# A change to a kernel

A Trainium2 kernel in raw Bass. Each change is traced through the code before it is run; then its result is given, and at the end why.

## The inputs

From the reference program:

~~~python
D_MODEL = 1024
BATCH = 1
SEQ = 256
DEPTH = 1
HEAD_DIM = 64
BLK = 128
NEG_INF = -1e30
SWA_WINDOW = 128
A_Q_HEADS = 4
A_KV_HEADS = 2
A_GROUP = A_Q_HEADS // A_KV_HEADS
A_COLS = (A_Q_HEADS + 2 * A_KV_HEADS) * HEAD_DIM
DILATED_PAIRS = ((128, 1), (512, 4), (2048, 16))
B_N_GROUPS = len(DILATED_PAIRS)
B_HEADS_PER_GROUP = 4
B_HEADS = B_N_GROUPS * B_HEADS_PER_GROUP
B_COLS = 3 * B_HEADS * HEAD_DIM
SEQ_ALIGN = BLK * max(d for _, d in DILATED_PAIRS)
C_HEADS = 8
C_NOPE = 64
C_ROPE = 32
C_V = 64
Q_LORA = 256
KV_LORA = 128
ROPE_THETA = 10000.0
C_COLS = Q_LORA + KV_LORA + C_ROPE
N_IN = A_COLS + B_COLS + C_COLS
D_MIX = A_Q_HEADS * HEAD_DIM + B_HEADS_PER_GROUP * HEAD_DIM + C_HEADS * C_V
N_BUCKETS = 32
MAX_DISTANCE = 2048
N_BIAS_HEADS = A_Q_HEADS + B_HEADS
N_GROUPS = 4
EXPERTS_PER_GROUP = 8
N_EXPERTS = N_GROUPS * EXPERTS_PER_GROUP
TOP_K = 2
D_EXPERT = 256
ROW_BLK = 256
DEEPNORM_ALPHA = (2 * DEPTH) ** 0.25
DEEPNORM_BETA = (8 * DEPTH) ** -0.25
def setup_inputs(seed=0):
    out = dict(first_inputs(seed))
    for name, value in second_inputs(seed + 1).items():
        if name != "x":
            out[name + "_2"] = value
    return out
def setup_inputs(seed=0):
    import zlib
    import numpy as np
    out = dict(_drawn_inputs(seed))
    spreads = {}
    factors = {'sinks': 7.357,
     'rel_bias': 2.99,
     'mla_q_norm': 4.641,
     'b_route_group': 4.45,
     'gqa_q_norm_2': 8.0,
     'gqa_k_norm_2': 8.0,
     'mem_norm_2': 8.0,
     'diff_lambda_2': 2.882,
     'diff_subln_2': 8.0,
     'b_route_expert': 2.982}
    for name, (base, spread) in spreads.items():
        noise = np.random.default_rng([zlib.crc32(name.encode()), seed]).standard_normal(out[name].shape)
        drawn = base * np.exp(spread * noise) if base else spread * noise
        out[name] = __import__('jax').numpy.asarray(drawn.astype(out[name].dtype))
    for name, factor in factors.items():
        out[name] = (out[name] * factor).astype(out[name].dtype)
    return out
~~~

## The kernel

This version passes the check below. Parts that the changes do not touch are left out, as marked.

~~~python
import math
from contextlib import ExitStack
import numpy as np
import concourse.bass as bass
from concourse import mybir
F32 = mybir.dt.float32
BF16 = mybir.dt.bfloat16
F32R = mybir.dt.float32r
I32 = mybir.dt.int32
ALU = mybir.AluOpType
ACT = mybir.ActivationFunctionType
X = mybir.AxisListType.X
P = 128
T = 256
D = 1024
KC = D // P
COLS = 256
SLOT = KC * COLS
RING = 12
NEG = -1.0e30
LOW = -3.0e38
HD = 64
A_HEADS, B_HEADS, B_GROUPS, C_HEADS = 4, 4, 3, 8
DILATIONS = (1, 4, 16)
C_QK, C_NOPE, C_ROPE = 96, 64, 32
# ... lines 26 to 29 left out
BIAS_HEADS = A_HEADS + B_HEADS * B_GROUPS
VALS = 3 * P - 1
GROUPS, PER_GROUP = 4, 8
EXPERTS = GROUPS * PER_GROUP
# ... lines 34 to 41 left out
LAYERS = 2
D_HEADS, G_HEADS, M_HEADS = 6, 6, 4
TILES2 = 24
V_TILES = (6, 7, 8, 16)
GATE_TILES = (9, 10, 11, 17, 18, 19, 22, 23)
# ... lines 47 to 51 left out
_at = 0
# ... lines 53 to 56 left out
def constants():
# ... lines 58 to 67 left out
    own = inv[p % 16][:, None]
# ... lines 69 to 92 left out
    for g, dil in enumerate(DILATIONS):
        at = A_HEADS + g * B_HEADS
# ... lines 95 to 106 stand in the diff
for _l in range(LAYERS):
# ... lines 108 to 120 stand in the diff
             ("cq", 0, 0), ("cq", 0, 1), ("cq", 1, 0), ("cq", 1, 1), ("avn",)]
    jobs += [("ck", k) for k in range(4)] + [("cv", 0), ("cv", 1)] + [("cqt", k) for k in range(4)]
# ... lines 123 to 125 left out
        fill += [("tile1", 4 + 2 * g), ("tile1", 5 + 2 * g), ("tile1", 10 + 2 * g), ("tile1", 11 + 2 * g),
                 ("bv", g, 0), ("bv", g, 1)]
    steps = [("A", 0, h) for h in range(A_HEADS)] + [("C", 0, h) for h in range(C_HEADS)]
    for n, s in enumerate(steps):
        turns.append((fill[n * len(fill) // 12:(n + 1) * len(fill) // 12], s))
    of_b = [[("mt", 0), ("mt", 1)], [("mt", 2), ("mt", 3)], [("mk", 0, 0), ("mk", 0, 1)], [("mk", 1, 0), ("mk", 1, 1)]]
# ... lines 132 to 140 stand in the diff
        jobs = [("xt2", l, tt, half) for tt in range(2) for half in range(2)]
        for n in range(6):
            jobs.append(("tile2", l, n))
            if n >= 1:
                jobs.append(("swap", l, n - 1))
        jobs += [("tile2", l, 6), ("swap", l, 5), ("tile2", l, 7), ("vn", l, 6), ("tile2", l, 8), ("vn", l, 7),
                 ("tile2", l, 9), ("vn", l, 8)]
# ... lines 148 to 150 left out
        tiles = [15, 16, 12, 13, 14, 17, 18, 20, 19, 10, 22, 21, 11, 23]
# ... lines 152 to 160 left out
        for n, s in enumerate(steps):
            first = [job for job in later[n] if job[0] == "swap"]
            last = [job for job in later[n] if job[0] != "swap"]
# ... lines 164 to 171 stand in the diff
JOB = {job: n for n, job in enumerate(JOBS)}
BY_DVE = [job[0] in TAKEN_BY_DVE for job in JOBS]
def taken(n):
    return sum(BY_DVE[m] == BY_DVE[n] for m in range(n + 1))
STEPS = [s for _, s in TURNS if isinstance(s, tuple)]
STEP = {s: n for n, s in enumerate(STEPS)}
# ... lines 178 to 180 left out
    return sum(S_JOBS[s[0]] for s in STEPS[:step])
def t_first(step):
    return sum(T_JOBS[s[0]] for s in STEPS[:step])
def opens(step):
    return STEPS[step] in (("A", 0, 0), ("D", 0, 0), ("D", 1, 0))
S_OWNER = [n for n, s in enumerate(STEPS) for _ in range(S_JOBS[s[0]])]
def item_of(job):
# ... lines 188 to 197 stand in the diff
    if kind == "bv":
# ... lines 199 to 206 stand in the diff
        return [f"in{job[1]}_{job[2] // 2}"]
    if kind == "y2":
        return [f"out{job[1]}_{job[2]}"]
    return []
LAST_JOB = {}
for _n, _job in enumerate(JOBS):
# ... lines 213 to 244 stand in the diff
        def sb(name, shape, dt=F32):
# ... lines 246 to 252 stand in the diff
                nc.sbuf_tensor("x_low", [P, KC * T], F32R) as x_low, \
                nc.sbuf_tensor("mix_low", [P, KC * T], F32R) as mix_low:
            pass
        ring = sb("ring", [P, RING * SLOT])
# ... lines 257 to 260 left out
        tiles = sb("tiles", [P, TILES2 * T])
# ... lines 262 to 265 left out
        bias = sb("bias", [P, BIAS_HEADS * T])
        probs = sb("probs", [P, 2 * 1152])
        probsT = sb("probsT", [P, 4 * 512])
        vecs = sb("vecs", [P, 41])
        small = sb("small", [P, 256])
# ... lines 271 to 276 stand in the diff
            return psum[:, n, :]
# ... lines 278 to 280 left out
        ident, swap, headsum, before = c_("ident"), c_("swap"), c_("headsum"), c_("before")
        slots = ring[:, :].rearrange("p (s k n) -> p s k n", s=RING, k=KC)
        x2 = x_nat[:, :].rearrange("p (t d) -> p t d", t=2)
        x4 = x_nat[:, :].rearrange("p (t k q) -> p t k q", t=2, k=KC)
        xT3 = xT[:, :].rearrange("p (k t) -> p k t", k=KC)
        y_nat = tiles[:, 0:2048].rearrange("p (t d) -> p t d", t=2)
# ... lines 287 to 299 stand in the diff
        qc3 = q_c[:, :].rearrange("p (h t) -> p h t", h=C_HEADS)
        kc3 = k_c[:, :].rearrange("p (h t) -> p h t", h=C_HEADS)
# ... lines 302 to 310 left out
        c_qT = mixT[:, 832:832 + 512].rearrange("p (k t) -> p k t", k=2)
# ... lines 312 to 317 stand in the diff
        mem_k = v_c[:, :].rearrange("p (l n t) -> p l n t", l=LAYERS, n=2)
        mem_v = v_nat[:, 1024:2048].rearrange("p (l t n) -> p l t n", l=LAYERS, t=2)
# ... lines 320 to 377 left out
        chosen, gates, rank = rcol(64), rcol(64), rcol(64)
# ... lines 379 to 385 left out
        loaded = [sem(f"loaded{s}") for s in range(RING)]
# ... lines 387 to 389 left out
        p_ready = sem("p_ready")
        p_act, p_dve = sem("p_act"), sem("p_dve")
# ... lines 392 to 396 left out
        o_ready, o_out = sem("o_ready"), sem("o_out")
# ... lines 398 to 405 left out
        y_ready, y0_out, y1_out, summed = sem("y_ready"), sem("y0_out"), sem("y1_out"), sem("summed")
        more_in, more_down_in, more_used = sem("more_in"), sem("more_down_in"), sem("more_used")
        moe_done = sem("moe_done")
        x_scaled = sem("x_scaled")
        y_sum, y_rstd, x_done = sem("y_sum"), sem("y_rstd"), sem("x_done")
        lam_sum, lam_exp = sem("lam_sum"), sem("lam_exp")
# ... lines 412 to 417 stand in the diff
        stored = sem("stored")
        def rope_nth(l, n):
            order = [j[2] for j in JOBS if j[0] == "swap" and j[1] == l]
            return l * len(order) + order.index(n) + 1
        def silu_nth(l, n):
            order = [j[2] for j in JOBS if j[0] == "tile2" and j[1] == l and j[2] in GATE_TILES]
            return l * len(order) + order.index(n) + 1
        def hsq_nth(l, n):
            order = [j[2] for j in JOBS if j[0] == "hsq" and j[1] == l]
            return l * len(order) + order.index(n) + 1
# ... lines 428 to 436 stand in the diff
                    return w[:, a:b].rearrange("(k p) n -> p k n", p=P)
# ... lines 438 to 456 left out
# ... lines 457 to 482 stand in the diff
                        if k == 0:
# ... lines 484 to 491 stand in the diff
                    sp.dma_start(ring[:, k * SLOT:(k + 1) * SLOT],
                                 w.rearrange("o (p k) n -> p (o k n)", p=P)).then_inc(loaded[k], 16)
            def small_loads():
# ... lines 495 to 503 left out
                sp.dma_start(sink, ins["sinks"][0].partition_broadcast(P)).then_inc(small_in, 16)
                sp.dma_start(route_b[0:GROUPS, :], ins["b_route_group"].rearrange("o g -> g o")).then_inc(small_in, 16)
                sp.dma_start(route_b[GROUPS:GROUPS + EXPERTS, :],
                               ins["b_route_expert"].rearrange("o g e -> (g e) o")).then_inc(small_in, 16)
                sp.dma_start(lam_p, ins["diff_lambda_2"].rearrange("l a d -> (l a d)").partition_broadcast(P)
                               ).then_inc(small_in, 16)
# ... lines 510 to 523 stand in the diff
                    sp.wait_ge(bias_out, 16)
# ... lines 525 to 530 stand in the diff
# ... lines 531 to 550 left out
# ... lines 551 to 558 stand in the diff
                sp.wait_ge(x_done, 2 * LAYERS - 1 + tt)
# ... lines 560 to 562 left out
        def _(pool):
# ... lines 564 to 567 left out
            for n, name in enumerate(("ln2_g", "ln2_b")):
                pool.dma_start(ln_row[:, n, :], ins[name][0].partition_broadcast(P)).then_inc(ln2_in, 16)
# ... lines 570 to 572 left out
# ... lines 573 to 597 stand in the diff
                return mm
# ... lines 599 to 603 left out
            def run(job, j):
                kind = job[0]
                dst = bank(6 + j % 2)
                if j >= 2:
                    if BY_DVE[j - 2]:
# ... lines 609 to 616 stand in the diff
# ... lines 617 to 625 left out
                elif kind == "cnat":
                    from_act(("xt", 3))
                    tt = job[1]
# ... lines 629 to 638 stand in the diff
# ... lines 639 to 652 left out
# ... lines 653 to 673 stand in the diff
                    for m in range(2):
                        h = 2 * job[1] + m
                        for tt in range(2):
# ... lines 677 to 687 stand in the diff
# ... lines 688 to 697 left out
                elif kind == "x1t":
                    pe.wait_ge(ln_done, 2)
# ... lines 700 to 708 stand in the diff
                    n = GROUPS + EXPERTS
# ... lines 710 to 720 left out
                elif kind == "xt2":
                    l, tt, half = job[1:]
                    pe.wait_ge(x_scaled, 2 * l + tt + 1)
# ... lines 724 to 737 stand in the diff
# ... lines 738 to 741 left out
                    from_act(("tile2", l, n))
# ... lines 743 to 746 left out
                elif kind == "hso":
                    l, n = job[1:]
# ... lines 749 to 763 stand in the diff
                    owner = S_OWNER[n - 3]
                    if STEPS[owner][0] in "AB":
                        pe.wait_ge(maxed, owner + 1)
                    else:
                        pe.wait_ge(exped, owner + 1)
# ... lines 769 to 774 left out
                        from_act(("tile1", tile))
# ... lines 776 to 792 left out
                        from_act(("tile1", 10 + 2 * g + 1))
# ... lines 794 to 829 left out
                        from_act(("tile2", l, 20 + h // 2))
# ... lines 831 to 1015 left out
        def _(act):
# ... lines 1017 to 1036 left out
                elif kind == "tile1":
# ... lines 1038 to 1080 left out
                elif kind == "tile2":
# ... lines 1082 to 1107 left out
                act.wait_ge(p_act, taken(JOB[("tile2", l, n)]))
# ... lines 1109 to 1164 left out
            def start_layer(l, tt):
# ... lines 1166 to 1169 left out
                link(act.activation(xn2[:, tt, :], x2[:, tt, :], ACT.Square, accum_out=x_sq[:, tt:tt + 1]))
# ... lines 1171 to 1192 stand in the diff
                link(inverse_root(mem_rs, mem_sq))
# ... lines 1194 to 1211 left out
            def experts():
# ... lines 1213 to 1217 left out
                with act.If(some):
                    with act.Fori(0, ROUNDS - 1) as r:
                        with act.Fori(0, BUNCHES) as g:
                            flag = act.value_load(flags[0:1, bass.ds(r * BUNCHES + g, 1)], min_val=0, max_val=1)
# ... lines 1222 to 1228 stand in the diff
            j = step = drained = 0
            gates_due = []
            for jobs, what in TURNS:
                if what in STEP:
                    step = STEP[what]
# ... lines 1234 to 1239 stand in the diff
                        high(n)
# ... lines 1241 to 1249 stand in the diff
                        if job[0] == "y2" and job[2] == 3:
# ... lines 1251 to 1255 left out
                        if job[0] == "tile2" and job[2] == 9 and job[1] == 0:
# ... lines 1257 to 1265 left out
                    if job[0] == "tile2" and job[2] in GATE_TILES:
# ... lines 1267 to 1270 left out
                elif what is not None:
# ... lines 1272 to 1276 left out
                    if what[0] in "DG" and STEP[what] - STEP[("D", what[1], 0)] in (4, 6, 8):
                        n = (STEP[what] - STEP[("D", what[1], 0)]) // 2 - 2
                        act.wait_ge(o_out, step - 2)
                        act.activation(sq_tile(n), mix3[:, n, :], ACT.Square).then_inc(o_squared, 1)
# ... lines 1281 to 1290 stand in the diff
            chain = [0]
# ... lines 1292 to 1393 left out
                        dve.wait_ge(p_act, taken(JOB[("tile2", l, n)]))
# ... lines 1395 to 1612 left out
            def experts():
# ... lines 1614 to 1618 left out
                with dve.If(some):
                    with dve.Fori(0, ROUNDS - 1) as r:
                        with dve.Fori(0, BUNCHES) as g:
                            flag = dve.value_load(flags[0:1, bass.ds(r * BUNCHES + g, 1)], min_val=0, max_val=1)
# ... lines 1623 to 1629 stand in the diff
                    for half in range(2):
# ... lines 1631 to 1638 left out
# ... lines 1639 to 1652 stand in the diff
                dve.wait_ge(sigmoid, silu_nth(l, n))
# ... lines 1654 to 1678 left out
            for jobs, what in TURNS:
                if what in STEP:
# ... lines 1681 to 1692 left out
# ... lines 1693 to 1715 stand in the diff
# ... lines 1716 to 1718 left out
                    if job[:2] == ("y1", 3):
                        dve.wait_ge(p_dve, taken(j))
# ... lines 1721 to 1725 left out
                    if job[0] == "tile2" and job[2] in GATE_TILES:
                        gates_due.append(job[1:])
                    if job == ("tile2", 0, 9):
# ... lines 1729 to 1743 left out
                elif what is None and jobs == []:
                    if drained == 0:
                        norms(step)
                        outs(step - 1)
# ... lines 1748 to 1754 stand in the diff
# ... lines 1755 to 1772 left out
~~~

## The check

Each version is built for the chip and then run in the instruction-level simulator with its race detector on. The run must end, and the outputs must be finite and agree with the reference within bounds. A version can fail by a data race, a semaphore race, a deadlock, NaN or inf, wrong values, a read of memory that it has not written, or a refusal by the build. The simulator fills memory that was never written with NaN and refuses most reads of bytes that still belong to an earlier tile. The race detector takes semaphore waits and drains, with what follows from them, as order. Queue order serves between TensorE's matmuls and transposes, except in the row-tile case below; on another engine it does not order a compute instruction's write after an earlier compute instruction's read, whatever the distance. It also counts as data races, when nothing orders them, two engines on one PSUM bank and 32-partition quadrant, reads included; two matmuls from different row tiles of one tiling mode into one bank and quadrant; and two Pool instructions in which different Q7 cores both read or both write the same 16 partitions, the cores being counted from each operand's start partition. A wait on an engine's compute instruction covers its earlier compute instructions. Most reads of SBUF or PSUM bytes last written under another tensor's name are refused, padding included.

## Change 1, to the kernel above

~~~diff
--- before.py
+++ after.py
@@ -95,12 +95,10 @@
         seen[at:at + B_HEADS] = (dist >= 0) & (dist % dil == 0) & (dist // dil <= P)
     return {"const_table": np.ascontiguousarray(table, dtype=f), "const_bucket": of_bucket,
             "const_unseen": np.where(seen, 0.0, NEG).astype(f)}
-ITEMS = (["c_q", "c_kv", "w_uq", "w_ukv", "a_q", "a_kv"]
+ITEMS = (["c_q", "c_kv", "a_q", "a_kv"]
          + [f"b_{x}{g}" for g in range(B_GROUPS) for x in "qkv"]
-         + [f"w_out{s}" for s in range(4)] + ["router"]
-         + [f"mem_{x}{l}" for l in range(LAYERS) for x in "kv"])
+         + ["mem_k0", "mem_k1"] + [f"w_out{s}" for s in range(4)] + ["mem_v0", "mem_v1"])
 FIRST_EXPERT = len(ITEMS)
-assert FIRST_EXPERT % RING == 0
 ITEMS += [f"expert{e}{y}" for b in range(BUNCHES) for x in ("gu", "d")
           for e in range(AT_ONCE * b, AT_ONCE * (b + 1)) for y in (("g", "u") if x == "gu" else ("d",))]
 LOAD_ORDER2 = [0, 1, 2, 3, 4, 7, 8, 6, 9, 10, 5, 11]
@@ -108,13 +106,16 @@
     ITEMS += [f"in{_l}_{n}" for n in LOAD_ORDER2] + [f"out{_l}_{s}" for s in range(4)]
 ITEM = {name: n for n, name in enumerate(ITEMS)}
 FIRST2 = FIRST_EXPERT + RING * BUNCHES
-RING2 = 5
-PIECES = {"router": 1 + GROUPS, "a_q": A_HEADS}
+MIXERS_RING = 5
+PIECES = {"a_q": A_HEADS}
 def slot_of(n):
-    return n % RING if n < FIRST2 else (n - FIRST2) % RING2
+    if n < FIRST_EXPERT:
+        return n % MIXERS_RING
+    return (n - FIRST_EXPERT) % RING if n < FIRST2 else (n - FIRST2) % MIXERS_RING
 def all_loaded(n):
     return 16 * sum(PIECES.get(ITEMS[m], 1) for m in range(n + 1) if slot_of(m) == slot_of(n))
 TAKEN_BY_DVE = ("bias", "xt2", "y1", "logit", "logitT", "rank", "swap")
+Y_ORDER = ((0, 0), (0, 1), (1, 0), (1, 1), (2, 0), (3, 0), (2, 1), (3, 1))
 def schedule():
     turns = []
     jobs = [("xt", k) for k in range(4)] + [("cnat", 0), ("cnat", 1), ("bias",), ("vec",), ("tile1", 0), ("tile1", 1), ("tile1", 2), ("ct",), ("ckt",), ("tile1", 3),
@@ -132,9 +133,9 @@
     for h in range(B_HEADS):
         turns.append((of_b[h], ("B", 0, h)))
     turns += [([], None), ([], None)]
-    jobs = [("y1", s, tt) for tt in range(2) for s in range(4)]
-    jobs += [("mv", 0, 0), ("mv", 0, 1), ("mv", 1, 0)]
-    jobs += [("x1t", k) for k in range(4)] + [("logit",), ("logitT",), ("mv", 1, 1), ("rank",)]
+    jobs = [("y1", s, tt) for s, tt in Y_ORDER]
+    jobs += [("mv", 0, 0), ("mv", 0, 1), ("mv", 1, 0), ("mv", 1, 1)]
+    jobs += [("x1t", k) for k in range(4)] + [("logit",), ("logitT",), ("rank",)]
     turns.append((jobs, None))
     turns.append(([], "experts"))
     for l in range(LAYERS):
@@ -164,8 +165,7 @@
             tile = [("tile2", l, tiles[n])] if n < len(tiles) else []
             turns.append((first + tile + last, s))
         turns += [([], None), ([], None)]
-        turns.append(([("y2", l, s, tt) for s, tt in ((0, 0), (0, 1), (1, 0), (1, 1), (2, 0), (3, 0), (2, 1), (3, 1))],
-                      None))
+        turns.append(([("y2", l, s, tt) for s, tt in Y_ORDER], None))
     return turns
 TURNS = schedule()
 JOBS = [job for jobs, _ in TURNS for job in jobs]
@@ -188,10 +188,6 @@
     kind = job[0]
     if kind == "cnat":
         return ["c_q", "c_kv"]
-    if kind == "cq":
-        return ["w_uq"]
-    if kind in ("ck", "cv"):
-        return ["w_ukv"]
     if kind == "tile1":
         n = job[1]
         return ["a_q"] if n < 2 else ["a_kv"] if n < 4 else [f"b_q{(n - 4) // 2}"] if n < 10 else [f"b_k{(n - 10) // 2}"]
@@ -199,8 +195,6 @@
         return [f"b_v{job[1]}"]
     if kind == "y1":
         return [f"w_out{job[1]}"]
-    if kind == "logit":
-        return ["router"]
     if kind in ("mk", "mv"):
         return [f"mem_{kind[1]}{job[1]}"]
     if kind == "tile2":
@@ -213,32 +207,44 @@
     for _name in item_of(_job):
         LAST_JOB[_name] = _n
 UNITS = 6
-TILES_OF = [[job[2] for job in JOBS if job[0] == "tile2" and job[1] == l] for l in range(LAYERS)]
+OF_TILES, OF_ITEMS = ("tile1", "tile2"), ("bv", "y1", "y2")
 SPLITS = []
-for _l in range(LAYERS):
-    SPLITS += [("tile2", _l, _n) for _n in TILES_OF[_l]] + [("y2", _l, _s) for _s in range(4)]
+for _job in JOBS:
+    _what = _job if _job[0] in OF_TILES else _job[:-1] if _job[0] in OF_ITEMS else None
+    if _what and _what not in SPLITS:
+        SPLITS.append(_what)
 SPLIT = {what: n for n, what in enumerate(SPLITS)}
+UNIT_OWNER = [n for n, what in enumerate(SPLITS) for _ in range(1 if what[0] in OF_TILES else 2)]
 def units_before(split):
-    return sum(1 if what[0] == "tile2" else 2 for what in SPLITS[:split])
+    return UNIT_OWNER.index(split)
 def users(split):
     what = SPLITS[split]
-    return [JOB[what]] if what[0] == "tile2" else [JOB[what + (tt,)] for tt in range(2)]
-UNIT_OWNER = [n for n, what in enumerate(SPLITS) for _ in range(1 if what[0] == "tile2" else 2)]
+    return [JOB[what]] if what[0] in OF_TILES else [JOB[what + (tt,)] for tt in range(2)]
 def freed_by(split):
-    first = units_before(split)
-    before = [UNIT_OWNER[u - UNITS] for u in range(first, len(UNIT_OWNER)) if UNIT_OWNER[u] == split and u >= UNITS]
+    before = [UNIT_OWNER[u - UNITS] for u, owner in enumerate(UNIT_OWNER) if owner == split and u >= UNITS]
     return max((max(users(b)) for b in before), default=-1)
+def item_split(split):
+    return ITEM[item_of(SPLITS[split] if SPLITS[split][0] in OF_TILES else SPLITS[split] + (0,))[0]]
+LAST_SPLIT = {item_split(n): n for n in range(len(SPLITS))}
+OPENING = [SPLIT[("tile1", 0)]] + [SPLIT[("tile2", l, 0)] for l in range(LAYERS)]
+AT_EXPERTS = range(OPENING[1], OPENING[1] + 3)
 SPLIT_AT = {}
-_at = 0
-for _n, _what in enumerate(SPLITS):
+_at = JOB[("bias",)]
+for _n in range(len(SPLITS)):
+    _phase = max(p for p in range(len(OPENING)) if OPENING[p] <= _n)
+    _ahead = _n - OPENING[_phase]
+    if _ahead >= 3:
+        _at = max(_at, users(_n - 3)[0])
+    elif _phase == 0 or _ahead == 2:
+        _at = max(_at, users(OPENING[_phase])[0] + _ahead - 2)
     _at = max(_at, freed_by(_n) + 1)
-    if _what[0] == "tile2":
-        _i = TILES_OF[_what[1]].index(_what[2])
-        if _i >= 2:
-            _at = max(_at, JOB[("tile2", _what[1], TILES_OF[_what[1]][max(_i - 3, 0)])])
-    if _n >= 3:
+    if _n not in AT_EXPERTS:
         SPLIT_AT.setdefault(_at, []).append(_n)
-FIRST_SPLITS = range(3)
+MIX_PARTS = [[(4, 8), (0, 3), (3, 4)]] + [[(0, 6), (6, 8)]] * LAYERS
+MIX_LAST = [[("C", 0, C_HEADS - 1), ("B", 0, 1), ("B", 0, B_HEADS - 1)]] + [
+    [("G", l, G_HEADS - 1), ("M", l, M_HEADS - 1)] for l in range(LAYERS)]
+def mix_part(phase, part):
+    return sum(len(parts) for parts in MIX_PARTS[:phase]) + part + 1
 def build(nc, ins, out):
     ctx = ExitStack()
     with ctx:
@@ -246,7 +252,7 @@
             return ctx.enter_context(nc.sbuf_tensor(name, shape, dt))
         def sem(name):
             return ctx.enter_context(nc.semaphore(name))
-        with nc.sbuf_tensor("slots_before", [P, RING2 * SLOT], F32), \
+        with nc.sbuf_tensor("slots_before", [P, MIXERS_RING * SLOT], F32), \
                 nc.sbuf_tensor("w_high", [P, UNITS * SLOT // 2], F32R) as w_high, \
                 nc.sbuf_tensor("w_low", [P, UNITS * SLOT // 2], F32R) as w_low, \
                 nc.sbuf_tensor("a_high", [P, KC * T], F32R) as a_high, \
@@ -271,6 +277,8 @@
         ident_b = sb("ident_b", [P, P], BF16)
         causal_b = sb("causal_b", [P, P], BF16)
         zeros_b = sb("zeros_b", [P, 512], BF16)
+        router_w = sb("router_w", [P, KC * (GROUPS + EXPERTS)])
+        router = router_w[:, :].rearrange("p (k n) -> p k n", k=KC)
         flags = sb("flags", [P, 2 * (ROUNDS - 1) * BUNCHES + 2], I32)
         psum = ctx.enter_context(nc.psum_tensor("psum", [P, 8, 512], F32))
         def bank(n):
@@ -287,13 +295,12 @@
         mix3 = mixT[:, :].rearrange("p (k t) -> p k t", k=KC)
         a_high3, x_low3, mix_low3 = (a[:, :].rearrange("p (k t) -> p k t", k=KC) for a in (a_high, x_low, mix_low))
         def split_of(n):
-            wide = P if SPLITS[n][0] == "tile2" else COLS
+            wide = P if SPLITS[n][0] in OF_TILES else COLS
             a = units_before(n) % UNITS * KC * P
             return [w[:, a:a + KC * wide].rearrange("p (k n) -> p k n", k=KC) for w in (w_high, w_low)]
         def raw_of(n):
-            kind, l, m = SPLITS[n]
-            s = slots[:, slot_of(ITEM[f"in{l}_{m // 2}" if kind == "tile2" else f"out{l}_{m}"])]
-            return s[:, :, P * (m % 2):P * (m % 2) + P] if kind == "tile2" else s
+            what, s = SPLITS[n], slots[:, slot_of(item_split(n))]
+            return s[:, :, P * (what[-1] % 2):P * (what[-1] % 2) + P] if what[0] in OF_TILES else s
         def as_f32(a):
             return a.bitcast(F32)
         tile3 = tiles[:, :].rearrange("p (n t) -> p n t", n=TILES2)
@@ -312,6 +319,8 @@
         c_kvT = mixT[:, 1344:1600]
         rope_t = mixT[:, 1600:2048]
         qc_nat = probs[:, 0:1536].rearrange("p (t n) -> p t n", t=2)
+        w_uq = tiles[:, 10 * T:10 * T + 1536].rearrange("p (k n) -> p k n", k=2)
+        w_ukv = tiles[:, 5 * T:5 * T + 1024]
         mem_nat = tiles[:, 4096:6144].rearrange("p (t d) -> p t d", t=2)
         mem4 = tiles[:, 4096:6144].rearrange("p (t k q) -> p t k q", t=2, k=KC)
         memT = [a[:, :].rearrange("p (k t) -> p k t", k=KC) for a in (xT, k_c)]
@@ -412,6 +421,7 @@
         sigmoid = sem("sigmoid")
         roped, squared, gate_silu, gated = sem("roped"), sem("squared"), sem("gate_silu"), sem("gated")
         o_squared, sub_done, k_copied = sem("o_squared"), sem("sub_done"), sem("k_copied")
+        router_in, latent_in = sem("router_in"), sem("latent_in")
         highs, lows = sem("highs"), sem("lows")
         x_highs, x_lows, mix_highs, mix_lows = sem("x_highs"), sem("x_lows"), sem("mix_highs"), sem("mix_lows")
         act_chain, dve_chain, moe_chain = sem("act_chain"), sem("dve_chain"), sem("moe_chain")
@@ -428,9 +438,6 @@
         block = ctx.enter_context(nc.Block())
         @block.sync
         def _(sp):
-            def last_split(n):
-                return max(m for m, (kind, l, k) in enumerate(SPLITS)
-                           if ITEMS[n] == (f"in{l}_{k // 2}" if kind == "tile2" else f"out{l}_{k}"))
             def source(name):
                 w_in, w_out = ins["w_in"][0], ins["w_out"][0]
                 def k_rows(w, a, b):
@@ -457,26 +464,19 @@
                 return k_rows(ins["w_out_2"][l], 256 * s, 256 * s + 256)
             def load(n):
                 name, s = ITEMS[n], slot_of(n)
-                if name == "w_uq":
-                    sp.dma_start(ring[:, s * SLOT:s * SLOT + 1536].rearrange("p (k n) -> p k n", k=2),
-                                 ins["w_uq"][0].rearrange("(k p) n -> p k n", p=P)).then_inc(loaded[s], 16)
-                elif name == "w_ukv":
-                    sp.dma_start(ring[:, s * SLOT:s * SLOT + 1024], ins["w_ukv"][0]).then_inc(loaded[s], 16)
-                elif name == "a_q":
+                if name == "a_q":
                     for m, h in enumerate((0, 2, 1, 3)):
                         sp.dma_start(slots[:, s, :, HD * m:HD * m + HD],
                                      ins["w_in"][0, :, HD * h:HD * h + HD].rearrange("(k p) n -> p k n", p=P)
                                      ).then_inc(loaded[s], 16)
-                elif name == "router":
-                    sp.dma_start(slots[:, s, :, 0:GROUPS],
-                                 ins["w_route_group"][0].rearrange("(k p) n -> p k n", p=P)).then_inc(loaded[s], 16)
-                    for g in range(GROUPS):
-                        sp.dma_start(slots[:, s, :, GROUPS + PER_GROUP * g:GROUPS + PER_GROUP * (g + 1)],
-                                     ins["w_route_expert"][0, g].rearrange("(k p) n -> p k n", p=P)
-                                     ).then_inc(loaded[s], 16)
                 else:
                     src = source(name)
                     sp.dma_start(slots[:, s, :, 0:src.shape[2]], src).then_inc(loaded[s], 16)
+            def used_up(n):
+                if n in LAST_SPLIT:
+                    sp.wait_ge(lows, LAST_SPLIT[n] + 1)
+                else:
+                    sp.wait_ge(p_ready, LAST_JOB[ITEMS[n]] + 1)
             def load_bunch(b, first):
                 for k in range(RING):
                     if not first:
@@ -484,8 +484,10 @@
                             sp.wait_ge(gu_ready, b)
                         if k == 2 * AT_ONCE:
                             sp.wait_ge(y_ready, 2 * b)
-                    elif FIRST_EXPERT + k >= RING:
-                        sp.wait_ge(p_ready, LAST_JOB[ITEMS[FIRST_EXPERT + k - RING]] + 1)
+                    elif k < MIXERS_RING:
+                        used_up(max(n for n in range(FIRST_EXPERT) if slot_of(n) == k))
+                    elif k == MIXERS_RING:
+                        sp.wait_ge(p_ready, JOB[("y1", 3, 1)] + 1)
                     name = ("w_expert_gate", "w_expert_up")[k % 2] if k < 2 * AT_ONCE else "w_expert_down"
                     e = k // 2 if k < 2 * AT_ONCE else k - 2 * AT_ONCE
                     w = ins[name][0, bass.ds(b * AT_ONCE + e, 1)]
@@ -510,14 +512,16 @@
             sp.dma_start(x2, ins["x"][0].rearrange("(t p) d -> p t d", p=P)).then_inc(x_in, 16)
             sp.dma_start(const[:, :], ins["const_table"]).then_inc(const_in, 16)
             for n in range(FIRST_EXPERT):
-                if n >= RING:
-                    sp.wait_ge(p_ready, LAST_JOB[ITEMS[n - RING]] + 1)
+                if n >= MIXERS_RING:
+                    used_up(n - MIXERS_RING)
                 load(n)
                 if n == 2:
                     small_loads()
+                    sp.dma_start(w_uq, ins["w_uq"][0].rearrange("(k p) n -> p k n", p=P)).then_inc(latent_in, 16)
+                    sp.dma_start(w_ukv, ins["w_ukv"][0]).then_inc(latent_in, 16)
                 if n == 4:
                     sp.dma_start(mem_nat, ins["mem_2"][0].rearrange("(t p) d -> p t d", p=P)).then_inc(mem_in, 16)
-                if n == RING - 1:
+                if n == MIXERS_RING:
                     sp.wait_ge(p_dve, taken(JOB[("bias",)]))
                     sp.dma_start(bias_dram, bias_sb.unsqueeze(1).to_broadcast([BIAS_HEADS, P, VALS])
                                  ).then_inc(bias_out, 16)
@@ -525,6 +529,13 @@
                     shifted = bass.AP(tensor=bias_dram.tensor, offset=P - 1,
                                       ap=[[VALS - 1, P], [P * VALS, BIAS_HEADS], [1, T]])
                     sp.dma_start(bias3, shifted).then_inc(bias_in, 16)
+                if n == MIXERS_RING + 1:
+                    sp.dma_start(router[:, :, 0:GROUPS],
+                                 ins["w_route_group"][0].rearrange("(k p) n -> p k n", p=P)).then_inc(router_in, 16)
+                    for g in range(GROUPS):
+                        sp.dma_start(router[:, :, GROUPS + PER_GROUP * g:GROUPS + PER_GROUP * (g + 1)],
+                                     ins["w_route_expert"][0, g].rearrange("(k p) n -> p k n", p=P)
+                                     ).then_inc(router_in, 16)
             load_bunch(0, True)
             with sp.Fori(1, BUNCHES) as b:
                 load_bunch(b, False)
@@ -551,8 +562,8 @@
             for n in range(FIRST2, len(ITEMS)):
                 if n == FIRST2:
                     sp.wait_ge(gu_ready, BUNCHES)
-                elif n >= FIRST2 + RING2:
-                    sp.wait_ge(lows, last_split(n - RING2) + 1)
+                elif n >= FIRST2 + MIXERS_RING:
+                    used_up(n - MIXERS_RING)
                 load(n)
             out2 = out[0].rearrange("(t p) d -> p t d", p=P)
             for tt in range(2):
@@ -573,25 +584,40 @@
         @block.tensor
         def _(pe):
             def arrived(name):
-                if ITEM[name] < FIRST2:
-                    pe.wait_ge(loaded[slot_of(ITEM[name])], all_loaded(ITEM[name]))
+                pe.wait_ge(loaded[slot_of(ITEM[name])], all_loaded(ITEM[name]))
             def product(dst, left, right, first, last):
                 pe.matmul(dst, left[0], right[0], start=first, stop=False)
                 pe.matmul(dst, left[0], right[1], start=False, stop=False)
                 return pe.matmul(dst, left[1], right[0], start=False, stop=last)
+            def turned_product(dst, job, phase):
+                pe.wait_ge(lows, SPLIT[job] + 1)
+                w = split_of(SPLIT[job])
+                for k in range(KC):
+                    if k in (0, 4) and SPLIT[job] == OPENING[phase]:
+                        pe.wait_ge(x_lows, 2 * phase + 1 + k // 4)
+                    mm = product(dst[:, 0:T], [a[:, k, :] for a in w], (a_high3[:, k, :], x_low3[:, k, :]),
+                                 k == 0, k == KC - 1)
+                return mm
+            def natural_product(dst, job, low, order, waits):
+                pe.wait_ge(lows, SPLIT[job[:-1]] + 1)
+                w = split_of(SPLIT[job[:-1]])
+                own = slice(P * job[-1], P * job[-1] + P)
+                for k in order:
+                    if k in waits:
+                        pe.wait_ge(mix_lows, waits[k])
+                    mm = product(dst[:, 0:COLS], (a_high3[:, k, own], low[:, k, own]), [a[:, k, :] for a in w],
+                                 k == order[0], k == order[-1])
+                return mm
+            def output_product(dst, job, phase):
+                order = [k for a, b in MIX_PARTS[phase] for k in range(a, b)]
+                waits = {a: mix_part(phase, n) for n, (a, b) in enumerate(MIX_PARTS[phase])}
+                return natural_product(dst, job, mix_low3, order, waits if job[-2:] == (0, 0) else {})
             def from_act(job):
                 pe.wait_ge(p_act, taken(JOB[job]))
             def from_dve(job):
                 pe.wait_ge(p_dve, taken(JOB[job]))
             def slot(name):
-                return slots[:, ITEM[name] % RING]
-            def flat(name, n):
-                s = ITEM[name] % RING
-                return ring[:, s * SLOT:s * SLOT + n]
-            def project(dst, w, a, b):
-                for k in range(KC):
-                    mm = pe.matmul(dst, w[:, k, a:b], xT3[:, k, :], start=(k == 0), stop=(k == KC - 1))
-                return mm
+                return slots[:, slot_of(ITEM[name])]
             def natural(dst, src, tt, w, a, b):
                 for k in range(KC):
                     mm = pe.matmul(dst, src[:, k, P * tt:P * tt + P], w[:, k, a:b], start=(k == 0), stop=(k == KC - 1))
@@ -609,8 +635,9 @@
                         pe.wait_ge(p_dve, taken(j - 2))
                     else:
                         pe.wait_ge(p_act, taken(j - 2))
-                for name in item_of(job):
-                    arrived(name)
+                if kind not in OF_TILES + OF_ITEMS:
+                    for name in item_of(job):
+                        arrived(name)
                 if kind == "vec":
                     pe.wait_ge(const_in, 16)
                     pe.wait_ge(vec_in, 16 * 10)
@@ -629,10 +656,7 @@
                     natural(dst[:, 0:Q_LORA], xT3, tt, slot("c_q"), 0, 256)
                     mm = natural(dst[:, Q_LORA:C_COLS], xT3, tt, slot("c_kv"), 0, C_COLS - Q_LORA)
                 elif kind == "tile1":
-                    from_act(("xt", 3))
-                    n = job[1]
-                    w = slot(item_of(job)[0])
-                    mm = project(dst[:, 0:T], w, P * (n % 2), P * (n % 2) + P)
+                    mm = turned_product(dst, job, 0)
                 elif kind == "avn":
                     from_act(("tile1", 3))
                     for tt in range(2):
@@ -653,21 +677,21 @@
                 elif kind == "cq":
                     from_act(("ct",))
                     tt, half = job[1:]
-                    w = flat("w_uq", 1536).rearrange("p (k n) -> p k n", k=2)
+                    pe.wait_ge(latent_in, 32)
                     for k in range(2):
                         mm = pe.matmul(dst[:, 0:384], c_qT[:, k, P * tt:P * tt + P],
-                                       w[:, k, 384 * half:384 * half + 384], start=(k == 0), stop=(k == 1))
+                                       w_uq[:, k, 384 * half:384 * half + 384], start=(k == 0), stop=(k == 1))
                 elif kind == "ck":
                     from_act(("ckt",))
-                    w = flat("w_ukv", 1024)
+                    pe.wait_ge(latent_in, 32)
                     for m in range(2):
                         h = 2 * job[1] + m
-                        mm = pe.matmul(dst[0:C_NOPE, T * m:T * m + T], w[:, P * h:P * h + C_NOPE], c_kvT,
+                        mm = pe.matmul(dst[0:C_NOPE, T * m:T * m + T], w_ukv[:, P * h:P * h + C_NOPE], c_kvT,
                                        start=True, stop=True)
                 elif kind == "cv":
                     from_act(("ckt",))
                     tt = job[1]
-                    w = flat("w_ukv", 1024).rearrange("p (h n) -> p h n", h=C_HEADS)[:, :, C_NOPE:P]
+                    w = w_ukv.rearrange("p (h n) -> p h n", h=C_HEADS)[:, :, C_NOPE:P]
                     mm = pe.matmul(dst, c_kvT[:, P * tt:P * tt + P], w, start=True, stop=True)
                 elif kind == "cqt":
                     pe.wait_ge(qc_roped, 1)
@@ -677,11 +701,9 @@
                             mm = pe.transpose(dst[0:C_QK, T * m + P * tt:T * m + P * tt + P],
                                               qc_nat[:, tt, C_QK * h:C_QK * h + C_QK], ident)
                 elif kind == "bv":
-                    g, tt = job[1:]
-                    mm = natural(dst[:, 0:256], xT3, tt, slot(f"b_v{g}"), 0, 256)
+                    mm = natural_product(dst, job, x_low3, range(KC), {})
                 elif kind == "y1":
-                    pe.wait_ge(o_out, STEP[("B", 0, B_HEADS - 1)] + 1)
-                    mm = natural(dst[:, 0:256], mix3, job[2], slot(item_of(job)[0]), 0, 256)
+                    mm = output_product(dst, job, 0)
                 elif kind == "mt":
                     pe.wait_ge(mem_scaled, 2)
                     mm = turn4(dst, mem4, job[1])
@@ -700,9 +722,9 @@
                     mm = turn4(dst, x4, job[1])
                 elif kind == "logit":
                     from_act(("x1t", 3))
-                    w = slot("router")
+                    pe.wait_ge(router_in, 16 * (1 + GROUPS))
                     for k in range(KC):
-                        mm = pe.matmul(dst[0:GROUPS + EXPERTS, 0:T], w[:, k, 0:GROUPS + EXPERTS], xT3[:, k, :],
+                        mm = pe.matmul(dst[0:GROUPS + EXPERTS, 0:T], router[:, k, :], xT3[:, k, :],
                                        start=(k == 0), stop=(k == KC - 1))
                 elif kind == "logitT":
                     from_dve(("logit",))
@@ -724,14 +746,7 @@
                     for c in range(4):
                         mm = pe.transpose(dst[:, P * c:P * c + P], xn4[:, tt, 4 * half + c, :], ident)
                 elif kind == "tile2":
-                    l, n = job[1:]
-                    pe.wait_ge(lows, SPLIT[job] + 1)
-                    w = split_of(SPLIT[job])
-                    for k in range(KC):
-                        if k in (0, 4) and n == TILES_OF[l][0]:
-                            pe.wait_ge(x_lows, 2 * l + 1 + k // 4)
-                        mm = product(dst[:, 0:T], [a[:, k, :] for a in w], (a_high3[:, k, :], x_low3[:, k, :]),
-                                     k == 0, k == KC - 1)
+                    mm = turned_product(dst, job, job[1] + 1)
                 elif kind == "vn":
                     l, n = job[1:]
                     from_act(("tile2", l, n))
@@ -749,15 +764,7 @@
                     pe.wait_ge(o_squared, 3 * l + n + 1)
                     mm = pe.matmul(dst[:, 0:T], headsum, sq_tile(n), start=True, stop=True)
                 elif kind == "y2":
-                    l, s, tt = job[1:]
-                    w = split_of(SPLIT[("y2", l, s)])
-                    pe.wait_ge(lows, SPLIT[("y2", l, s)] + 1)
-                    own = slice(P * tt, P * tt + P)
-                    for k in range(KC):
-                        if k in (0, KC - 2):
-                            pe.wait_ge(mix_lows, 2 * l + (1 if k == 0 else 2))
-                        mm = product(dst[:, 0:256], (a_high3[:, k, own], mix_low3[:, k, own]), [a[:, k, :] for a in w],
-                                     k == 0, k == KC - 1)
+                    mm = output_product(dst, job, job[1] + 1)
                 mm.then_inc(p_ready, 1)
             def s_bank(n):
                 if n >= 3:
@@ -1171,22 +1178,25 @@
                 link(inverse_root(x_rs[:, tt:tt + 1], x_sq[:, tt:tt + 1], 1.0 / D, eps6))
                 act.activation(xn2[:, tt, :], x2[:, tt, :], ACT.Copy, scale=x_rs[:, tt:tt + 1]).then_inc(x_scaled, 1)
             def high(n):
-                kind, l, m = SPLITS[n]
-                item = ITEM[f"in{l}_{m // 2}" if kind == "tile2" else f"out{l}_{m}"]
+                item = item_split(n)
                 act.wait_ge(loaded[slot_of(item)], all_loaded(item))
                 if freed_by(n) >= 0:
                     act.wait_ge(p_ready, freed_by(n) + 1)
                 act.activation(split_of(n)[0], raw_of(n), ACT.Copy).then_inc(highs, 1)
-            def x_high(l, half):
-                act.wait_ge(p_dve, taken(JOB[("xt2", l, 1, half)]))
+            def x_high(phase, half):
+                if phase == 0:
+                    act.wait_ge(p_act, taken(JOB[("xt", 3)]))
+                else:
+                    act.wait_ge(p_dve, taken(JOB[("xt2", phase - 1, 1, half)]))
                 own = slice(4 * half, 4 * half + 4)
                 act.activation(a_high3[:, own, :], xT3[:, own, :], ACT.Copy).then_inc(x_highs, 1)
-            def mix_high(l, part):
+            def mix_high(phase, part):
                 if part == 0:
-                    act.wait_ge(p_ready, JOB[("tile2", l, TILES_OF[l][-1])] + 1)
-                    act.wait_ge(gated, D_HEADS // 2 * (l + 1))
-                act.wait_ge(o_out, STEP[("G", l, G_HEADS - 1) if part == 0 else ("M", l, M_HEADS - 1)] + 1)
-                own = slice(0, KC - 2) if part == 0 else slice(KC - 2, KC)
+                    act.wait_ge(p_ready, max(users(SPLIT[("y1", 0) if phase == 0 else ("y2", phase - 1, 0)] - 1)) + 1)
+                    if phase:
+                        act.wait_ge(gated, D_HEADS // 2 * phase)
+                act.wait_ge(o_out, STEP[MIX_LAST[phase][part]] + 1)
+                own = slice(*MIX_PARTS[phase][part])
                 act.activation(a_high3[:, own, :], mix3[:, own, :], ACT.Copy).then_inc(mix_highs, 1)
             def memory():
                 act.wait_ge(mem_sum, 1)
@@ -1222,7 +1232,7 @@
                             with act.If(flag):
                                 n = act.value_load(flags[0:1, bass.ds(r * BUNCHES + g + 56, 1)], min_val=0, max_val=55)
                                 bunch(n + BUNCHES)
-                for n in FIRST_SPLITS:
+                for n in AT_EXPERTS:
                     high(n)
                 for tt in range(2):
                     layer_stats(1, tt)
@@ -1234,6 +1244,8 @@
                     exps(step)
                     if what == ("C", 0, 0):
                         memory()
+                    if what == ("B", 0, 2):
+                        mix_high(0, 0)
                     drained = 0
                 for job in jobs:
                     for n in SPLIT_AT.get(j, ()):
@@ -1241,9 +1253,12 @@
                     if job[0] == "xt2" and job[3] == 0 and job[1:3] != (1, 0):
                         start_layer(*job[1:3])
                     if job[0] == "xt2" and job[2] == 1:
-                        x_high(job[1], job[3])
+                        x_high(job[1] + 1, job[3])
                     if not BY_DVE[j]:
                         take(job, j)
+                        if job == ("xt", 3):
+                            for half in range(2):
+                                x_high(0, half)
                         if job == ("tile1", 0):
                             act.wait_ge(c_sums, 1)
                             inverse_root(c_rs, c_sq).then_inc(c_rstd, 1)
@@ -1281,10 +1296,14 @@
                 elif jobs == []:
                     if drained == 0:
                         if STEPS[step][0] == "M":
-                            mix_high(STEPS[step][1], 0)
+                            mix_high(STEPS[step][1] + 1, 0)
+                        else:
+                            mix_high(0, 1)
                         take_turned(step)
                     elif STEPS[step][0] == "M":
-                        mix_high(STEPS[step][1], 1)
+                        mix_high(STEPS[step][1] + 1, 1)
+                    else:
+                        mix_high(0, 2)
                     drained += 1
         @block.vector
         def _(dve):
@@ -1623,7 +1642,7 @@
                             with dve.If(flag):
                                 n = dve.value_load(flags[0:1, bass.ds(r * BUNCHES + g + 56, 1)], min_val=0, max_val=55)
                                 bunch(n + BUNCHES, g, r)
-                for n in FIRST_SPLITS:
+                for n in AT_EXPERTS:
                     low(n)
                 for tt in range(2):
                     dve.wait_ge(moe_done, tt + 1)
@@ -1639,14 +1658,16 @@
             def low(n):
                 dve.wait_ge(highs, n + 1)
                 dve.tensor_tensor(split_of(n)[1], raw_of(n), as_f32(split_of(n)[0]), ALU.subtract).then_inc(lows, 1)
-            def x_low_part(l, half):
-                dve.wait_ge(x_highs, 2 * l + half + 1)
+            def x_low_part(phase, half):
+                dve.wait_ge(x_highs, 2 * phase + half + 1)
+                if phase == 0:
+                    dve.wait_ge(p_ready, JOB[("cnat", 1)] + 1)
                 own = slice(4 * half, 4 * half + 4)
                 dve.tensor_tensor(x_low3[:, own, :], xT3[:, own, :], as_f32(a_high3[:, own, :]), ALU.subtract
                                   ).then_inc(x_lows, 1)
-            def mix_low_part(l, part):
-                dve.wait_ge(mix_highs, 2 * l + part + 1)
-                own = slice(0, KC - 2) if part == 0 else slice(KC - 2, KC)
+            def mix_low_part(phase, part):
+                dve.wait_ge(mix_highs, mix_part(phase, part))
+                own = slice(*MIX_PARTS[phase][part])
                 dve.tensor_tensor(mix_low3[:, own, :], mix3[:, own, :], as_f32(a_high3[:, own, :]), ALU.subtract
                                   ).then_inc(mix_lows, 1)
             def silu(l, n):
@@ -1693,23 +1714,28 @@
                     for n in lows_due:
                         low(n)
                     subs_due, gates_due, lows_due = [], [], []
+                    if what == ("B", 0, 3):
+                        mix_low_part(0, 0)
                     if what[0] == "D" and what[2] == 3:
                         exchange(what[1])
                     drained = 0
                 for job in jobs:
-                    if job[0] in ("xt2", "y2") or what is None and job[0] == "tile2":
+                    if job == ("bias",):
+                        for half in range(2):
+                            x_low_part(0, half)
+                    if what is None:
                         for n in lows_due:
                             low(n)
                         lows_due = []
                     lows_due = lows_due + SPLIT_AT.get(j, [])
-                    if job[0] == "ct":
+                    if job == ("tile1", 0):
                         latent_norm()
                         lambda_sums()
                     if BY_DVE[j]:
                         take(job, j)
                     if job[0] == "xt2" and job[2:] == (1, 1):
                         for half in range(2):
-                            x_low_part(job[1], half)
+                            x_low_part(job[1] + 1, half)
                     if job == ("cq", 0, 0):
                         dve.wait_ge(mem_in, 16)
                         link(rms(mem_sq[:, 0:1], mem_nat[:, 0, :], D, mem_junk, 1e-6))
@@ -1748,7 +1774,9 @@
                     else:
                         outs(step)
                     if STEPS[step][0] == "M":
-                        mix_low_part(STEPS[step][1], drained)
+                        mix_low_part(STEPS[step][1] + 1, drained)
+                    else:
+                        mix_low_part(0, drained + 1)
                     drained += 1
 _INS = ["x", "w_in", "w_out", "sinks", "rel_bias", "mla_q_norm", "mla_kv_norm", "w_uq", "w_ukv", "ln1_g", "ln1_b",
         "w_route_group", "b_route_group", "w_route_expert", "b_route_expert", "w_expert_gate", "w_expert_up",
~~~

### Trace

1. Hunks in order:
- ITEMS, slots: `w_uq`, `w_ukv` and `router` leave the ring. Items before the experts use `n % 5`, experts `(n-21) % 12`, later items `(n-FIRST2) % 5`.
- Schedule: `Y_ORDER` for y1 and y2; `("mv",1,1)` moves before x1t.
- Splits: tile1, bv and y1 join tile2 and y2 in `SPLITS`, with new `SPLIT_AT`, `OPENING`, `AT_EXPERTS` and `MIX_PARTS`.
- build: new `router_w` (288 fp32), `w_uq` and `w_ukv` as views of `tiles`, semaphores `router_in` and `latent_in`.
- sync: `used_up`, first-bunch waits, bias at n=5, router at n=6.
- tensor: shared product helpers; tile1, bv and y1 read high/low pairs.
- scalar, vector: `x_high`, `mix_high`, `x_low_part`, `mix_low_part` gain phase 0; lows flush in every None turn; `latent_norm` moves to tile1 0.

2. Item numbers: c_q 0, c_kv 1, a_q 2, a_kv 3, b_q0 4, b_k0 5, b_v0 6, b_q1 7, b_k1 8, b_v1 9, b_q2 10, b_k2 11, b_v2 12, mem_k0 13, mem_k1 14, w_out0..3 15..18, mem_v0 19, mem_v1 20. FIRST_EXPERT is 21. `slot_of` restarts experts at slot 0, so the removed assert has no printed purpose left. `load_bunch` writes slot k, and expert k maps to k. `all_loaded` counts by the same function. `slot(name)` was changed too.

3. Splits: 0..3 are tile1 0..3; 4..7 are tile1 4,5,10,11; 8 bv0; 9..12 tile1 6,7,12,13; 13 bv1; 14..17 tile1 8,9,14,15; 18 bv2; 19..22 y1; 23 the first tile2. Two-unit splits start at units 8, 14, 20, 22, 24, 26, 28, modulo 6: 2, 2, 2, 4, 0, 2, 4. None wraps. Tile2 starts at unit 30, modulo 6 zero, as the old placement did. Each layer adds 24 + 8 units, so later starts stay even. Slices stay inside 6 units.

4. Can the opening deadlock? Jobs: xt 0..3, cnat 4,5, bias 6, vec 7, tile1 0,1,2 at 8,9,10, ct 11, ckt 12, tile1 3 at 13. Highs: split 0 at 6, 1 at 7, 2 and 3 at 8, 4 at 9, 5 at 10, 6 at 13. Scalar emits both x_highs after taking xt 3. Vector at job 6 waits for them and for cnat 1, neither of which needs the bias. At 7 it runs low(0), at 8 low(1) and then `latent_norm`. Scalar's `c_sums` wait follows taking tile1 0, which needs only lows 1. If `latent_norm` waits on `c_rstd`, scalar reaches it without any later low. The body of `latent_norm` and the line that appends the opening turn are left out; the first member of `steps` is A 0 0, which fits an opening turn of None. No cycle shows.

5. Fill jobs idx 0..17 over twelve steps go 1,2,1,2,... Lows flush one turn after their high. Split 8: high at idx 1 (turn 1), low in turn 2, used in turn 3. Split 13: high at idx 7 (turn 5), low turn 6, used turn 7. Split 17: high at idx 12 (turn 8), low turn 9, used turn 10. Split 18: high at idx 13 (turn 9), low turn 10, used turn 11. All precede use.

6. Loads against those splits. Load 5 waits p_ready of cnat 1; 7 waits lows 2; 8 lows 4; 9 lows 6; 10 lows 8; 11 lows 9; 12 lows 11; 13 lows 13; 14 lows 14; 15 lows 16; 16 lows 18; 17 lows 19; 18 waits mk 0 1; 19 mk 1 1; 20 lows 20. High(19) at idx 14 (turn 9) needs load 15, hence low(15), issued in turn 7. High(20) at idx 16 needs load 16, hence low(17), turn 9. High(21), after bv2, needs low(18), turn 10. High(22) at job y1(1,0) needs mk 0 1, already run. Its low comes at y1(1,1), before y1(3,0). No cycle.

7. Unit reuse. `freed_by` makes scalar wait on p_ready for the last reader; vector's low waits `highs`, so it inherits that order. Raw slot reuse waits `lows`, and each low waited for the scalar read. A DMA refill therefore follows both reads. One load is in flight per slot; a_q's four pieces are awaited in full. The Trainium skill's DMA page says only the full count means the data landed: `latent_in` 32 (two DMAs) and `router_in` 80 (five) are full counts.

8. Is phase 0 of `x_low` safe in memory? Columns: 5 + 3 + 3 slots, a_high is slot 11, x_low slot 12, mix_low slot 13. The ring has 12 slots, so these last two lie on tensors declared in left-out lines 257 to 260. The printed wait `JOB[("cnat", 1)] + 1` is exactly what an in-place overwrite of xT would need: cnat is the last direct reader of xT3. Under that placement avn reads tile 3, and tile1 and bv now read x_low, so no stale xT read remains. The placement itself cannot be confirmed.

9. Under it, the next xT writer is memT in the B turns. Its copy follows PE's mt, which follows bv2's x_low reads, so it is ordered. For mixT, part (4,8) is written after C7's output and after the high read; C's mixT latents are used up. Parts (0,3) and (3,4) follow B1 and B3: chunk 2 holds B heads 0,1 and chunk 3 heads 2,3. Vector outputs chunk 3 in the drain before part 2. Elementwise in-place subtraction waits for scalar's read through `mix_highs`.

10. Counts: mix_lows reach 1,2,3 in phase 0; PE waits 1 at k=4, 2 at k=0, 3 at k=3, order 4..7,0..2,3. Phase 1 waits 4 and 5. `job[-2:] == (0, 0)` matches y1 and y2 first jobs. x_lows: 1,2 then 3,4. `start` falls on order[0]=4 and `stop` on 3, a sound group. The removed o_out wait of y1 is covered by the mix_lows chain.

11. a_high: `mix_high(0,0)` waits for bv2's last product, so PE no longer reads x's high. Later parts follow that wait on scalar.

12. Expert loads: k=0 waits mv 1 1, later than all y1, so slots 5..11 (w_high, w_low, a_high) are free; the k=5 wait agrees. AT_EXPERTS 23..25 wait for y1 readers in high, then vector lows follow. Highs are issued in numeric order: 22 at y1, then 23..25.

13. Y_ORDER: the hook at `("y1", 3)` comes at (3,0), after (0,0),(1,0),(2,0), and at (3,1) after the rest. mv 1 1 reads k_c memory; x1t then writes xT after PE's mv 0 reads. Order holds.

14. Views: w_uq is columns 2560..4095 of `tiles`, w_ukv 1280..2303, mem_nat 4096 on. They do not overlap. cq, ck and cv run in the opening; tile1 4 and up, if kept in tiles by number, are copied after those PE reads. Whether another early view lies there is in left-out lines. Router_w is its own tensor, written by five DMAs covering columns 0..35 of each k. It adds 1152 bytes; the total cannot be formed.

15. Forecast: no fault is found in slots, counts or order. The riskiest access is x_low's phase 0 write, closed for direct xT readers by the cnat 1 wait. Residual risk lies in unseen tile views and total space. A pass is expected.

Verdict before the run: it passes the check (chance of passing: 80 in 100).

### Result

The version passed the check.

## Why change 1 passed

A near version deadlocked:

~~~text
DeadlockException: Deadlock detected!
simulate(): machine quiescent with 17 timeline(s) still parked — deadlock:
  core 0 I-380: parked on SemWait { wait: SyncWait { sync_type: semaphore, id: 123, ant_name: Some("p_ready"), wait_mode: sem_ge_imm, wait_value: Some(51), wait_reg: None }, receive_overhead_ns: 8 }
  core 0 I-4665: parked on SemWait { wait: SyncWait { sync_type: semaphore, id: 102, ant_name: Some("loaded2"), wait_mode: sem_ge_imm, wait_value: Some(32), wait_reg: None }, receive_overhead_ns: 4 }
[cut]
~~~

From that version to this one (the hunks that bear on the fault; 2 others are left out):

~~~diff
--- before.py
+++ after.py
@@ -96,5 +96,5 @@
     return {"const_table": np.ascontiguousarray(table, dtype=f), "const_bucket": of_bucket,
             "const_unseen": np.where(seen, 0.0, NEG).astype(f)}
-ITEMS = (["c_q", "c_kv", "w_uq", "w_ukv", "a_q", "a_kv"]
+ITEMS = (["c_q", "c_kv", "a_q", "a_kv"]
          + [f"b_{x}{g}" for g in range(B_GROUPS) for x in "qkv"]
          + ["mem_k0", "mem_k1"] + [f"w_out{s}" for s in range(4)] + ["mem_v0", "mem_v1"])
@@ -189,8 +189,4 @@
     if kind == "cnat":
         return ["c_q", "c_kv"]
-    if kind == "cq":
-        return ["w_uq"]
-    if kind in ("ck", "cv"):
-        return ["w_ukv"]
     if kind == "tile1":
         n = job[1]
@@ -324,4 +320,6 @@
         rope_t = mixT[:, 1600:2048]
         qc_nat = probs[:, 0:1536].rearrange("p (t n) -> p t n", t=2)
+        w_uq = tiles[:, 10 * T:10 * T + 1536].rearrange("p (k n) -> p k n", k=2)
+        w_ukv = tiles[:, 5 * T:5 * T + 1024]
         mem_nat = tiles[:, 4096:6144].rearrange("p (t d) -> p t d", t=2)
         mem4 = tiles[:, 4096:6144].rearrange("p (t k q) -> p t k q", t=2, k=KC)
@@ -467,10 +465,5 @@
             def load(n):
                 name, s = ITEMS[n], slot_of(n)
-                if name == "w_uq":
-                    sp.dma_start(ring[:, s * SLOT:s * SLOT + 1536].rearrange("p (k n) -> p k n", k=2),
-                                 ins["w_uq"][0].rearrange("(k p) n -> p k n", p=P)).then_inc(loaded[s], 16)
-                elif name == "w_ukv":
-                    sp.dma_start(ring[:, s * SLOT:s * SLOT + 1024], ins["w_ukv"][0]).then_inc(loaded[s], 16)
-                elif name == "a_q":
+                if name == "a_q":
                     for m, h in enumerate((0, 2, 1, 3)):
                         sp.dma_start(slots[:, s, :, HD * m:HD * m + HD],
@@ -525,4 +518,6 @@
                 if n == 2:
                     small_loads()
+                    sp.dma_start(w_uq, ins["w_uq"][0].rearrange("(k p) n -> p k n", p=P)).then_inc(latent_in, 16)
+                    sp.dma_start(w_ukv, ins["w_ukv"][0]).then_inc(latent_in, 16)
                 if n == 4:
                     sp.dma_start(mem_nat, ins["mem_2"][0].rearrange("(t p) d -> p t d", p=P)).then_inc(mem_in, 16)
@@ -686,19 +678,19 @@
                     from_act(("ct",))
                     tt, half = job[1:]
-                    w = flat("w_uq", 1536).rearrange("p (k n) -> p k n", k=2)
+                    pe.wait_ge(latent_in, 32)
                     for k in range(2):
                         mm = pe.matmul(dst[:, 0:384], c_qT[:, k, P * tt:P * tt + P],
-                                       w[:, k, 384 * half:384 * half + 384], start=(k == 0), stop=(k == 1))
+                                       w_uq[:, k, 384 * half:384 * half + 384], start=(k == 0), stop=(k == 1))
                 elif kind == "ck":
                     from_act(("ckt",))
-                    w = flat("w_ukv", 1024)
+                    pe.wait_ge(latent_in, 32)
                     for m in range(2):
                         h = 2 * job[1] + m
-                        mm = pe.matmul(dst[0:C_NOPE, T * m:T * m + T], w[:, P * h:P * h + C_NOPE], c_kvT,
+                        mm = pe.matmul(dst[0:C_NOPE, T * m:T * m + T], w_ukv[:, P * h:P * h + C_NOPE], c_kvT,
                                        start=True, stop=True)
                 elif kind == "cv":
                     from_act(("ckt",))
                     tt = job[1]
-                    w = flat("w_ukv", 1024).rearrange("p (h n) -> p h n", h=C_HEADS)[:, :, C_NOPE:P]
+                    w = w_ukv.rearrange("p (h n) -> p h n", h=C_HEADS)[:, :, C_NOPE:P]
                     mm = pe.matmul(dst, c_kvT[:, P * tt:P * tt + P], w, start=True, stop=True)
                 elif kind == "cqt":
~~~

The weak point is the five-slot ring in the opening. In the near version `w_uq` is item 2 and `b_k0` item 7, both slot 2, so `b_k0` needs `loaded2` at 32, the value parked at I-4665. Its split, `("tile1", 10)`, is number 6, and `SPLIT_AT` puts it at job 13, so `high(6)` runs before `take` of `("tile1", 3)`.

The refill of slot 2 waits in `used_up` for the last `cq`, job 17, that is `p_ready` 18. `cq` job 15 waits for scalar to take job 13, because `run` waits for `taken(j - 2)`. `p_ready` stops at 15, and the ring closes: scalar, load, tensor, scalar.

That link is likely among the cut lines. The printed wait for 51 (I-380) is no slot release: by the printed lists job 50 is `("mt", 3)`, so it is likely a bystander.

`ITEMS = (["c_q", "c_kv", "a_q", "a_kv"]` makes `b_k0` item 5 in slot 0, freed by `("cnat", 1)`, `p_ready` 6. `w_uq` and `w_ukv` sit in `tiles` behind `latent_in` 32, so no slot waits for `cq` or `cv`. The rule comes from the code: an in-order engine must not wait for a load whose slot is freed only by work behind its own next take.

The trace in hindsight. The forecast was right. Steps 4 and 6 decided it: step 4 has `high(6)` at job 13, and step 6 has load 5 (`b_k0`) waiting only for `cnat` 1, the link that the near version lacked. 

Step 4 leaned on the left-out body of `latent_norm` and on the opening turn; steps 8 and 9 leaned on where x_low and mix_low lie; step 14 leaned on unseen views of `tiles` and on the space total. The pass settles these for the simulator: no cycle, no race there, and the kernel fits. On a chip, not run.

To carry over. When a weight ring shrinks and copies run ahead of the products, take each copy's load, find the job that frees its slot, and check that this job does not need, through the two-bank `taken(j - 2)` wait, a take that the copying engine issues after the copy.
